# A change to a kernel

A Trainium2 kernel in Tile for eight cores. Each change is traced through the code before it is run; then its result is given, and at the end why.

## The inputs

From the reference program:

~~~python
D_MODEL = 1024
BATCH = 1
SEQ = 256
DEPTH = 1
N_HEADS_A = 8
HEAD_DIM = 64
WIDTH_A = N_HEADS_A * HEAD_DIM
IDX_HEADS = 8
IDX_DIM = 64
TOPK_MAX = 256
N_HEADS_B = 8
WIDTH_B = N_HEADS_B * HEAD_DIM
N_BUCKETS = 32
MAX_DISTANCE = 128
PEER_HEADS = 8
N_KEYS = 128
N_EXPERTS = N_KEYS * N_KEYS
PEER_QDIM = 256
PEER_HALF = PEER_QDIM // 2
PEER_TOPK = 16
Q_BLOCK = 128
TOK_CHUNK = 128
EPS = 1e-6
IN_SPLIT_SIZES = (WIDTH_A, WIDTH_A, WIDTH_A,
                  IDX_HEADS * IDX_DIM, IDX_DIM, IDX_HEADS,
                  WIDTH_B, WIDTH_B, WIDTH_B,
                  D_MODEL, D_MODEL)
IN_WIDTH = 3 * WIDTH_A + IDX_HEADS * IDX_DIM + IDX_DIM + IDX_HEADS + 3 * WIDTH_B + 2 * D_MODEL
kernel_name = "hybrid_dsa_stickbreak_peer_block"
_drawn_inputs = setup_float32
def setup_float32(seed: int = 0) -> dict:
    key = jax.random.key(0)
    ks = jax.random.split(key, 20)
    D = D_MODEL
    nrm = jax.random.normal
    x = nrm(ks[0], (BATCH, SEQ, D), jnp.float32)
    c = nrm(ks[1], (BATCH, D), jnp.float32)
    w_ada = nrm(ks[2], (DEPTH, D, 6 * D), jnp.float32) * (0.5 * D ** -0.5)
    b_ada = nrm(ks[3], (DEPTH, 6 * D), jnp.float32) * 0.01
    norm1_g = 1.0 + 0.05 * nrm(ks[4], (DEPTH, D), jnp.float32)
    norm2_g = 1.0 + 0.05 * nrm(ks[5], (DEPTH, D), jnp.float32)
    w_in = nrm(ks[6], (DEPTH, D, IN_WIDTH), jnp.float32) * D ** -0.5
    rel_bias = nrm(ks[7], (N_BUCKETS, N_HEADS_A), jnp.float32) * 0.5
    w_proj_a = nrm(ks[8], (DEPTH, WIDTH_A, D), jnp.float32) * WIDTH_A ** -0.5
    w_proj_b = nrm(ks[9], (DEPTH, WIDTH_B, D), jnp.float32) * WIDTH_B ** -0.5
    w_out = nrm(ks[10], (DEPTH, D, D), jnp.float32) * D ** -0.5
    peer_wq = nrm(ks[11], (DEPTH, D, PEER_HEADS * PEER_QDIM), jnp.float32) * D ** -0.5
    peer_sub_keys = nrm(ks[12], (DEPTH, PEER_HEADS, 2, N_KEYS, PEER_HALF), jnp.float32) * PEER_HALF ** -0.5
    peer_u = nrm(ks[13], (DEPTH, N_EXPERTS, D), jnp.float32) * D ** -0.5
    peer_v = nrm(ks[14], (DEPTH, N_EXPERTS, D), jnp.float32) * PEER_HEADS ** -0.5
    final_g = 1.0 + 0.05 * nrm(ks[15], (D,), jnp.float32)
    return {"x": x, "c": c, "w_ada": w_ada, "b_ada": b_ada, "norm1_g": norm1_g, "norm2_g": norm2_g,
            "w_in": w_in, "rel_bias": rel_bias, "w_proj_a": w_proj_a, "w_proj_b": w_proj_b,
            "w_out": w_out, "peer_wq": peer_wq, "peer_sub_keys": peer_sub_keys, "peer_u": peer_u,
            "peer_v": peer_v, "final_g": final_g}
def setup_float32(seed=0):
    import zlib
    import numpy as np
    out = dict(_drawn_inputs(seed))
    spreads = {}
    factors = {'b_ada': 5.488, 'norm1_g': 4.382, 'norm2_g': 4.082, 'rel_bias': 3.143}
    for name, (base, spread) in spreads.items():
        noise = np.random.default_rng([zlib.crc32(name.encode()), seed]).standard_normal(out[name].shape)
        drawn = base * np.exp(spread * noise) if base else spread * noise
        out[name] = __import__('jax').numpy.asarray(drawn.astype(out[name].dtype))
    for name, factor in factors.items():
        out[name] = (out[name] * factor).astype(out[name].dtype)
    return out
def setup_inputs():
    return {k: jnp.asarray(v).astype(jnp.bfloat16) for k, v in setup_float32(0).items()}
~~~

## The kernel

This version passes the check below. Parts that the changes do not touch are left out, as marked.

~~~python
import math
import numpy as np
import ml_dtypes
import concourse.bass as bass
import concourse.tile as tile
from concourse import mybir
from concourse.kernels.custom_comms.mesh import (
    tile_mesh_allgather_device,
    tile_mesh_alltoall_device,
)
F32 = mybir.dt.float32
BF = mybir.dt.bfloat16
U32 = mybir.dt.uint32
AF = mybir.ActivationFunctionType
ALU = mybir.AluOpType
AX = mybir.AxisListType
GROUPS = [list(range(8))]
MESH = ("core_a", "core_b", "hbm")
D = 1024
T = 256
# ... lines 21 to 23 left out
C_QB, C_KB, C_VB, C_GA, C_GB = 2120, 2632, 3144, 3656, 4680
# ... lines 25 to 39 left out
def _constants():
    bf = ml_dtypes.bfloat16
    st = np.zeros((128, 672), np.float32)
# ... lines 43 to 55 left out
    ci = np.zeros((128, 241), np.uint32)
# ... lines 57 to 73 left out
def kernel(tc, ins, outs):
    nc = tc.nc
    PE, V, S, G = nc.tensor, nc.vector, nc.scalar, nc.gpsimd
    out = outs[0]
    def bc(ap, axis, shape):
        return ap.unsqueeze(axis).to_broadcast(list(shape))
# ... lines 80 to 83 left out
    def after(dma, ev):
        tc.add_manual_dep(
# ... lines 86 to 97 stand in the diff
    pid_v = nc.vector.partition_id()
    with (
        tc.sbuf_pool(name="keep", bufs=1) as kp,
        tc.sbuf_pool(name="arena", bufs=1) as ar,
# ... lines 102 to 108 stand in the diff
        def acc(shape, dt=F32):
            n_acc[0] += 1
            return ps.tile(shape, dt, tag="acc", bufs=4, name=f"acc{n_acc[0]}")
        def mmt(shape, dt=F32):
            n_acc[0] += 1
            return ps.tile(shape, dt, tag="mm", bufs=2, name=f"mm{n_acc[0]}")
        def trt(shape, dt=BF):
            n_acc[0] += 1
            return ps.tile(shape, dt, tag="tr", bufs=2, name=f"tr{n_acc[0]}")
        w_ada_sb = ar.tile([128, 6144], BF, name="w_ada_sb", offset=0)
# ... lines 119 to 121 left out
        st = kp.tile([128, 672], BF, name="st")
# ... lines 123 to 127 left out
        wv = w_in[0].rearrange("(k p) n -> p k n", p=128)
        nrow = wk.tile([72, 128], BF, name="nrow")
        wc = ar.tile([128, 8, 640], BF, name="wc", offset=12 * KB)
        wqi = ar.tile([128, 8, 512], BF, name="wqi", offset=22 * KB)
        wki = wk.tile([128, 8, 72], BF, name="wki")
        ident = st[:, 0:128]
        negtri = st[:, 128:256]
        rep = st[0:32, 256:384]
# ... lines 136 to 139 left out
        ones = kp.tile([128, 128], BF, name="ones")
# ... lines 141 to 149 left out
        epst = kp.tile([128, 1], F32, name="epst")
# ... lines 151 to 155 left out
        sh2, G2, gt2 = mod[:, 24:32], mod[:, 32:40], mod[:, 40:48]
        sc = wk.tile([128, 2], BF, name="sc")
        lw = []
        def ada_part(lo, n, nm):
            md_ps = mmt([128, n, 2])
            for m in range(n):
                PE.matmul(
                    md_ps[:, m, :], w_ada_sb[:, 128 * (lo + m) : 128 * (lo + m) + 128], sc[:], start=True, stop=True
                )
            ml = kp.tile([128, n], F32, name=nm + "_l")
            ev = V.tensor_reduce(ml[:], md_ps[:], AX.X, ALU.add)
            mr = kp.tile([128, 8, n], F32, name=nm + "_r")
            if nm == "md1":
                return mr, ml, ev
            tile_mesh_allgather_device(tc, mr[:], ml[:], "R p f -> S p R f", replica_groups=GROUPS, stream=nm)
            return mr, ev
        def ada_reduce(mr, lo, n):
            V.tensor_reduce(mod[:, lo : lo + n], mr[:].rearrange("p r q -> p q r"), AX.X, ALU.add)
        def ada_finish(mr, lo, n):
# ... lines 175 to 181 stand in the diff
                for _ in range(n):
                    PE.matmul(wz_ps[:], ones[:], wz[:], start=True, stop=True)
            S.activation(warm[:, 0:1], warm[:, 1:2], AF.Sigmoid)
            keep_warm(9)
            sig = wk.tile([128, 1], F32, name="sig")
            S.activation(sig[:], c_sb[:], AF.Sigmoid)
            nc.scalar.dma_start(out=nrow[24:72, :], in_=ins["b_ada"][0, :].rearrange("(k p) -> k p", p=128))
# ... lines 189 to 198 left out
            with tc.collective(replica_groups=GROUPS, shared_outs=[mr1[:]], sems=1) as cc:
                im = cc.remote_dma_broadcast_einops(mr1[:], ml1[:], remote_sem=cc.sems[0], repeat="R p f -> S p R f")
# ... lines 201 to 213 left out
                g1, g2, fg, bada = nvec[:, 0:8], nvec[:, 8:16], nvec[:, 16:24], nvec[:, 24:72]
# ... lines 215 to 234 left out
                S.activation(junk3[:], x_sb[:, 1, :], AF.Square, scale=1.0 / 32.0, accum_out=ms[:, 1:2])
                xt_pss = []
                for h in range(2):
                    xt_ps = trt([128, 4, T])
                    for k in range(4):
                        for a in range(2):
                            d0 = (4 * h + k) * 128
# ... lines 242 to 247 stand in the diff
                keep_warm(3)
                cc.wait_inc(cc.sems[0], im, acquire=[mr1[:]])
            hno = wk.tile([128, 8, 2, 32], BF, name="hno")
            dg = ar.tile([128, 2, 128], F32, name="dg", offset=72 * KB)
            wkf = ar.tile([128, 8, 64], F32, name="wkf", offset=64 * KB)
            wks = ar.tile([128, 8, 2, 64], BF, name="wks", offset=66 * KB)
# ... lines 254 to 286 left out
            for h in range(2):
                sl = slice(256 * h, 256 * h + 256)
                lw.append(nc.sync.dma_start(out=wqi[:, :, sl], in_=wv[:, :, C_QI + 256 * h : C_QI + 256 * h + 256]))
            oh = wk.tile([32, 512], BF, name="oh")
            lw.append(nc.sync.dma_start(out=oh[:], in_=oh_d[:, :]))
            rb = wk.tile([32, 8], BF, name="rb")
            lw.append(nc.sync.dma_start(out=rb[:], in_=ins["rel_bias"][:, :]))
            dy = kp.tile([128, 320], BF, name="dy")
            for j, off in enumerate((C_KA, C_KB, C_VA, C_VB, C_QA, C_QB)):
                if j in (2, 3):
                    continue
# ... lines 298 to 304 stand in the diff
                    nc.sync.dma_start(out=wc[:, :, 64 * j : 64 * j + 64], in_=wv[:, :, bass.ds(pid * 64 + off, 64)])
                )
            for d_ in lw:
                after(d_, ev_mod)
# ... lines 309 to 322 stand in the diff
                    PE.matmul(p[:], w[:, k, cols : cols + 128], hnT[:, k, :], start=(k == 0), stop=(k == 7))
                return evac(p)
            self_ = wk.tile([128, 32], F32, name="self_")
            R = ar.tile([128, 2, T], F32, name="R", offset=72 * KB)
            qi_ps = mmt([128, 4, 2, 32])
# ... lines 328 to 349 left out
            kiT = wk.tile([128, T], F32, name="kiT")
            V.tensor_tensor(kiT[:], ki_ps[:], rsb[:], ALU.mult)
# ... lines 352 to 360 stand in the diff
                    for g in range(4):
# ... lines 362 to 366 left out
            S.copy(wi[:], wi_ps[:])
            S.copy(self_[:], sel)
            for b in range(2):
                sp_ = acc([128, T])
                for g in range(4):
                    PE.matmul(
                        sp_[32 * g : 32 * g + 32, :], qiT[64 * b : 64 * b + 64, g, :], kiT[64 * b : 64 * b + 64, :],
# ... lines 374 to 386 stand in the diff
                for k in range(8):
                    PE.matmul(
                        v_ps[:, a, :], hnT[:, k, 128 * a : 128 * a + 128], wc[:, k, 128:256],
# ... lines 390 to 411 stand in the diff
        with tc.collective(replica_groups=GROUPS, shared_outs=[kr[:], qr[:], vr[:]], sems=3) as cc:
            i1 = cc.remote_dma_broadcast_einops(kr[:], kl[:], remote_sem=cc.sems[0], repeat="R p f -> S p R f")
            i2 = cc.remote_dma_broadcast_einops(qr[:], q_l[:], remote_sem=cc.sems[1], rearrange="R p S f -> S p R f")
            i3 = cc.remote_dma_broadcast_einops(vr[:], vl[:], remote_sem=cc.sems[2], repeat="R p f -> S p R f")
            ev_vs = last_ins()
# ... lines 417 to 425 stand in the diff
                    lambda p, j=j: S.activation(
# ... lines 427 to 430 left out
        gate_r = kp.tile([128, 8, 64], BF, name="gate_r")
# ... lines 432 to 466 stand in the diff
            skip_group_check=True,
        )
        for a in range(2):
            for h in range(8):
                PE.matmul(
# ... lines 472 to 477 stand in the diff
        S.activation(spf[:], zf, AF.Softplus)
        S.activation(sp[:], zf, AF.Softplus)
        spl = wk.tile([128, 2, 256], BF, name="spl")
        G.tensor_tensor(spl[:], sp[:], spf[:], ALU.subtract)
# ... lines 482 to 487 stand in the diff
        )
        aT = wk.tile([128, 2, 8, 32], BF, name="aT")
        S.activation(aT[:], z_ps[:], AF.Exp)
        yb_ps = mmt([128, 4, 32])
        for h in range(8):
            r0 = 64 * (h % 2)
            for a in range(2):
                PE.matmul(
                    yb_ps[r0 : r0 + 64, h // 2, :], vr[:, h, 128 * a + 64 : 128 * a + 128], aT[:, a, h, :],
                    start=(a == 0), stop=(a == 1),
# ... lines 498 to 518 stand in the diff
            S.activation(pe_[:, b, :], lg[:, b, :], AF.Exp, bias=nmx[:, b : b + 1], accum_out=psums[:, b : b + 1])
        prec = wk.tile([128, 2], F32, name="prec")
        V.reciprocal(prec[:], psums[:])
# ... lines 522 to 527 stand in the diff
                PE.matmul(
# ... lines 529 to 532 left out
        S.copy(pT[:, 1], pt_ps[:, 1])
        ya_ps = mmt([128, 4, 32])
        for b in range(2):
            for g in range(4):
                for a in range(2):
                    PE.matmul(
                        ya_ps[64 * b : 64 * b + 64, g, :], vr[:, 2 * g + b, 128 * a : 128 * a + 64],
                        pT[:, b, a, 32 * g : 32 * g + 32], start=(a == 0), stop=(a == 1),
# ... lines 541 to 551 stand in the diff
                V.tensor_copy(uT[:, i], ut_ps[:])
            else:
                S.copy(uT[:, i], ut_ps[:])
        hact = ar.tile([128, 16, 256], BF, name="hact", offset=16 * KB)
        def mm1_half(p, i2, ii):
            i = 2 * i2 + ii
            for k in range(8):
                PE.matmul(
                    p[:, ii, :].rearrange("p (f r t) -> p f r t", f=2, r=8), uT[:, i, k, :],
                    hn2v[:, k].rearrange("p r (f t) -> p f r t", f=2), start=(k == 0), stop=(k == 7),
                )
        def mm1(i2, now=True):
            p = (acc if i2 in (3, 4) else mmt)([128, 2, 256])
            for ii in range(2):
                mm1_half(p, i2, ii)
            if now:
                mm1_act(i2, p)
            return p
        def mm1_act(i2, p):
# ... lines 571 to 589 stand in the diff
            for n in range(8):
                for m in range(8):
                    PE.matmul(
                        po[:, m, :], wout[:, n, 128 * m : 128 * m + 128], mg[:, n, :], start=(n == 0 and m == 0),
                        stop=(n == 7), skip_group_check=True,
                    )
            x1t = wk.tile([128, 8, 32], F32, name="x1t")
            V.tensor_mul(x1t[:], po[:], bc(gt1, 2, [128, 8, 32]))
            x1 = kp.tile([128, 8, 32], F32, name="x1")
            V.tensor_add(x1[:], x1t[:], xoT[:])
            sq2 = wk.tile([128, 8, 32], BF, name="sq2")
# ... lines 601 to 607 stand in the diff
            m2_ = wk.tile([128, 32], F32, name="m2_")
            S.activation(m2_[:], p2[:], AF.Sqrt, bias=epst[:, 0:1])
            r2 = wk.tile([128, 32], F32, name="r2")
            V.reciprocal(r2[:], m2_[:])
# ... lines 612 to 632 stand in the diff
            ssend = [ar.tile([128, 8, 32], F32, name=f"ssend{f}", offset=(64 + f) * KB) for f in range(2)]
            srecv = [ar.tile([128, 8, 32], F32, name=f"srecv{f}", offset=(66 + f) * KB) for f in range(2)]
# ... lines 635 to 640 stand in the diff
                            q_ps[f][:].rearrange("p (r t) -> p r t", r=8), wq[:, k, 128 * f : 128 * f + 128], hn2v[:, k],
                            start=(k == 0), stop=(k == 7),
                        )
                    (S.copy if f else V.tensor_copy)(qhT[:, f], q_ps[f][:])
                incs = []
                for f in range(2):
                    PE.matmul(st_ps[f][:], keysT[:, f], qhT[:, f], start=True, stop=True)
                    ev_s = V.scalar_tensor_tensor(
                        ssend[f][:].bitcast(U32), st_ps[f][:].rearrange("p (s t) -> p s t", s=8).bitcast(U32),
                        0xFFFFFF80, bc(ci[:, 240:241], 1, [128, 8, 32]), ALU.bitwise_and, ALU.bitwise_or,
                    )
                    incs.append(
                        cc.remote_dma_broadcast_einops(
# ... lines 654 to 670 stand in the diff
            s_wk = ar.tile([128, 4, 128], F32, name="s_wk", offset=70 * KB)
            for f in range(2):
# ... lines 673 to 678 left out
                for h in range(2):
# ... lines 680 to 688 stand in the diff
            for h in range(2):
                s1, s2 = tv[:, 2 * h, :], tv[:, 2 * h + 1, :]
                c1 = cand[:, h, 0:64].rearrange("p (a b) -> p a b", b=4)
                V.tensor_tensor(c1, bc(s1, 2, [128, 16, 4]), bc(s2[:, 0:4], 1, [128, 16, 4]), ALU.add)
                c2 = cand[:, h, 64:112].rearrange("p (b a) -> p b a", a=4)
                V.tensor_tensor(c2, bc(s2[:, 4:16], 2, [128, 12, 4]), bc(s1[:, 0:4], 1, [128, 12, 4]), ALU.add)
# ... lines 695 to 710 left out
            G.tensor_scalar(ncv[:], cv[:, :, 0], -1.0, None, ALU.mult)
            pk = wk.tile([128, 3, 32], F32, name="pk")
            gs = wk.tile([128, 2], F32, name="gs")
# ... lines 714 to 721 stand in the diff
            V.tensor_scalar(abu[:, 1], cvu, 15, None, ALU.bitwise_and)
            ab = wk.tile([128, 2, 32], BF, name="ab")
            V.tensor_copy(ab[:], abu[:])
            o1 = ar.tile([128, 2, 2, 8, 32], BF, name="o1", offset=68 * KB)
# ... lines 726 to 751 left out
            grecv = [ar.tile([128, 8, 256], BF, name=f"grecv{h}", offset=(8 + 4 * h) * KB) for h in range(2)]
# ... lines 753 to 758 left out
            def mk_mul(eng, oh_, sl, n):
                eng.tensor_tensor(oh_, oh_, bc(pkb[:, 2, sl], 2, [128, n, 128, 2]), ALU.mult)
            def mk_g(f, q, eng):
                gp = (trt if (f, q) in ((1, 2), (1, 3)) else acc)([128, 4, 128], F32)
                for tt in range(4):
                    t = 4 * q + tt
                    PE.matmul(gp[:, tt, :], ohB[f][:, t // 2, :, t % 2], ohA[f][:, t // 2, :, t % 2], start=True, stop=True)
# ... lines 766 to 772 stand in the diff
                    mk_eq(ohB[f][:, sh], 1, sl, 4)
                    mk_eq(ohA[f][:, sh], 0, sl, 4)
                    mk_mul(V, ohA[f][:, sh], sl, 4)
                def g_send(f):
                    incg.append(
                        cc.remote_dma_broadcast_einops(
# ... lines 779 to 815 stand in the diff
                    hv = hact[:, i, 128 * f : 128 * f + 128].rearrange("p (r t) -> p r t", r=8)
                    V.tensor_tensor(hv, gv, hv, ALU.mult)
                cc.wait_inc(cc.sems[0], incg[0], acquire=[grecv[0][:]])
                for i in range(16):
                    mk_coef(0, i)
                    mm2(0, i, 0, 8)
                    if i == 3:
                        oh_step(1, 1)
                        mk_g(1, 2, S)
# ... lines 825 to 885 stand in the diff
~~~

## The check

Each version is built for the chip and then run in the instruction-level simulator with its race detector on. The run must end, and the outputs must be finite and agree with the reference within bounds. A version can fail by a data race, a semaphore race, a deadlock, NaN or inf, wrong values, a read of memory that it has not written, or a refusal by the build. The simulator fills memory that was never written with NaN and refuses most reads of bytes that still belong to an earlier tile. Tile gives a tile its slot at its first write; tiles of one tag take their slots in the order in which the code first writes them, while other ready work may be reordered; a deadlock over slots is found when the kernel is built.

## Change 1, to the kernel above

~~~diff
--- before.py
+++ after.py
@@ -86,12 +86,13 @@
             dma.ins, ev if isinstance(ev, str) else ev.ins.name,
             mybir.DependencyInfo(mybir.DependencyClass.Sync, mybir.DependencyReason.DATA), reason="pace",
         )
+    ET = mybir.EngineType
     st_np, oh_np, ci_np, dy_np = _constants()
     st_d = nc.inline_tensor(st_np, "cst_bf")
     oh_d = nc.inline_tensor(oh_np, "cst_oh")
     ci_d = nc.inline_tensor(ci_np, "cst_u32")
     dy_d = nc.inline_tensor(dy_np, "cst_dyn")
-    bias_d = nc.dram_tensor("bias_scratch", [8, 32, 512], BF)
+    bias_d = nc.dram_tensor("bias_scratch", [8, 32, 288], BF)
     x, c = ins["x"], ins["c"]
     w_in, w_ada = ins["w_in"], ins["w_ada"]
     pid = nc.sync.partition_id()
@@ -102,7 +103,7 @@
         tc.sbuf_pool(name="arena2", bufs=1) as ar2,
         tc.sbuf_pool(name="work", bufs=1) as wk,
         tc.psum_pool(name="ps", bufs=1) as ps,
-        tc.manual_schedule(engines={mybir.EngineType.SP}),
+        tc.manual_schedule(engines={ET.SP, ET.PE, ET.DVE, ET.Activation}),
     ):
         KB = 1024
         n_acc = [0]
@@ -175,7 +176,6 @@
             ada_reduce(mr, lo, n)
             V.tensor_mul(mod[:, lo : lo + n], mod[:, lo : lo + n], mA[:, lo : lo + n])
             V.tensor_add(mod[:, lo : lo + n], mod[:, lo : lo + n], mB[:, lo : lo + n])
-        ET = mybir.EngineType
         with tc.manual_schedule(engines={ET.PE, ET.DVE, ET.Activation, ET.Pool}):
             wz_ps = acc([128, 512])
             def keep_warm(n):
@@ -242,6 +242,7 @@
                             PE.transpose(xt_ps[:, k, 128 * a : 128 * a + 128], x_sb[:, a, d0 : d0 + 128], ident)
                     xt_pss.append(xt_ps)
                 S.copy(xT[:, 0:4, :], xt_pss[0][:])
+                keep_warm(4)
                 rstd = wk.tile([128, 2], F32, name="rstd")
                 G.tensor_scalar(rstd[:], ms[:], EPS, None, ALU.add)
                 G.tensor_tensor(rstd[:], rstd[:], mhalf[:, 0:2], ALU.pow)
@@ -298,7 +299,7 @@
                 lw.append(
                     nc.sync.dma_start(out=wc[:, :, 64 * j : 64 * j + 64], in_=wv[:, :, bass.ds(pid * 64 + off, 64)])
                 )
-            lw.append(nc.sync.dma_start(out=st[:, 128:672], in_=st_d[:, 128:672]))
+            lw.append(nc.sync.dma_start(out=st[:, 128:416], in_=st_d[:, 128:416]))
             lw.append(nc.sync.dma_start(out=dy[:], in_=dy_d[bass.ds(pid * 128, 128), :]))
             for j, off in ((2, C_VA), (3, C_VB)):
                 lw.append(
@@ -309,14 +310,15 @@
             causneg = dy[0:32, 0:256]
             strictneg = dy[:, 256:320].rearrange("p (a t) -> p a t", a=2)
             bulk = list(lw)
-            def bulk_load(out_ap, in_ap):
+            def bulk_load(out_ap, in_ap, depth=3):
                 d_ = nc.sync.dma_start(out=out_ap, in_=in_ap)
-                after(d_, bulk[-3])
+                after(d_, bulk[-depth])
                 bulk.append(d_)
                 return d_
             for h in range(2):
-                sl = slice(2048 + 2048 * h, 4096 + 2048 * h)
-                bulk_load(w_ada_sb[:, sl], w_ada[0, :, sl])
+                sl = slice(2048 + 1536 * h, 3584 + 1536 * h)
+                bulk_load(w_ada_sb[:, sl], w_ada[0, :, sl], depth=5)
+            bulk_load(wc[:, :, 384:640], wv[:, :, bass.ds(pid * 256 + C_GA, 256)], depth=4)
             def proj_T(w, cols, evac):
                 p = acc([128, T])
                 for k in range(8):
@@ -352,9 +354,6 @@
             V.tensor_scalar(kiT[:], kiT[:], kib[:, 0:1], None, ALU.add)
             bd_ps = mmt([8, 512])
             PE.matmul(bd_ps[:], rb[:], oh[:], start=True, stop=True)
-            bd = wk.tile([8, 512], BF, name="bd")
-            S.copy(bd[:], bd_ps[:])
-            nc.sync.dma_start(out=bias_d[:, :, :], in_=bc(bd[:], 1, [8, 32, 512]))
             wi_ps = mmt([128, 2])
             for k in range(8):
                 for j in range(2):
@@ -374,13 +373,16 @@
                         start=True, stop=True,
                     )
                 V.tensor_scalar(R[:, b, :], sp_[:], 0.0, wi[:, b : b + 1], ALU.max, ALU.mult)
+            bd = wk.tile([8, 288], BF, name="bd")
+            V.tensor_copy(bd[:], bd_ps[:, bass.ds(224 - pid_v * 32, 288)])
+            nc.sync.dma_start(out=bias_d[:, :, :], in_=bc(bd[:], 1, [8, 32, 288]))
             kl = kp.tile([128, 256], BF, name="kl")
             ev_k = proj_T(wc, 0, lambda p: S.copy(kl[:], p[:]))
             sc_ps = mmt([32, T])
             for b in range(2):
                 PE.matmul(sc_ps[:], self_[:], R[:, b, :], start=(b == 0), stop=(b == 1))
             q_l = kp.tile([128, 8, 32], BF, name="q_l")
-            proj_T(wc, 256, lambda p: S.mul(q_l[:].rearrange("p a t -> p (a t)"), p[:], 0.125))
+            ev_q = proj_T(wc, 256, lambda p: S.mul(q_l[:].rearrange("p a t -> p (a t)"), p[:], 0.125))
             vl = kp.tile([128, 256], BF, name="vl")
             v_ps = acc([128, 2, 128])
             for a in range(2):
@@ -390,22 +392,21 @@
                         start=(k == 0), stop=(k == 7),
                     )
             S.copy(vl[:].rearrange("p (a n) -> p a n", a=2), v_ps[:])
-        after(bulk_load(wc[:, :, 384:640], wv[:, :, bass.ds(pid * 256 + C_GA, 256)]), ev_k)
         wpab = ar.tile([128, 2, 4, D], BF, name="wpab", offset=32 * KB)
-        def load_wp(j, nm):
-            for h in range(2):
-                bulk_load(
-                    wpab[:, j, 2 * h : 2 * h + 2],
-                    ins[nm][0].rearrange("(k p) n -> p k n", p=128)[:, 2 * h : 2 * h + 2],
-                )
-        load_wp(1, "w_proj_b")
+        def load_wp(j, nm, h, ev=None):
+            d_ = bulk_load(
+                wpab[:, j, 2 * h : 2 * h + 2], ins[nm][0].rearrange("(k p) n -> p k n", p=128)[:, 2 * h : 2 * h + 2]
+            )
+            if ev is not None:
+                after(d_, ev)
+        load_wp(1, "w_proj_b", 0, ev_k)
         bias = wk.tile([128, 2, 256], BF, name="bias")
         for g in range(4):
-            src = bass.AP(
-                tensor=bias_d, offset=(255 + 32768 * g) - pid * 32, ap=[[511, 32], [16384, 2], [1, 256]]
-            )
+            src = bass.AP(tensor=bias_d, offset=31 + 18432 * g, ap=[[287, 32], [9216, 2], [1, 256]])
             nc.sync.dma_start(out=bias[32 * g : 32 * g + 32], in_=src)
-        load_wp(0, "w_proj_a")
+        load_wp(1, "w_proj_b", 1, ev_q)
+        load_wp(0, "w_proj_a", 0)
+        load_wp(0, "w_proj_a", 1)
         kr = ar.tile([128, 8, 256], BF, name="kr", offset=24 * KB)
         vr = ar.tile([128, 8, 256], BF, name="vr", offset=28 * KB)
         qr = kp.tile([128, 8, 32], BF, name="qr")
@@ -417,9 +418,17 @@
             cc.wait_inc(cc.sems[0], i1, acquire=[kr[:]])
             cc.wait_inc(cc.sems[1], i2, acquire=[qr[:]])
             cc.wait_inc(cc.sems[2], i3, acquire=[vr[:]])
+        works = [wk.tile([32, T], F32, name=f"work{i}") for i in range(2)]
+        V.tensor_add(works[0][:], sc_ps[:], causneg)
+        def topk(lo, hi):
+            for r in range(lo, hi):
+                m8 = wk.tile([32, 8], F32, name="m8", bufs=2)
+                V.max(m8[:], works[r % 2][:])
+                V.match_replace(works[1 - r % 2][:], m8[:], works[r % 2][:], -3.0e38)
+        topk(0, 3)
         gate_l = kp.tile([128, 8, 2, 32], BF, name="gate_l")
         with tc.manual_schedule(engines={mybir.EngineType.PE}):
-            mr2, _ = ada_part(16, 32, "md2")
+            mr2, _ = ada_part(16, 24, "md2")
             for j in range(2):
                 proj_T(
                     wc, 384 + 128 * j,
@@ -432,35 +441,24 @@
         tile_mesh_alltoall_device(
             tc, gate_r[:], gate_l[:].rearrange("p a j t -> p a (j t)"), replica_groups=GROUPS, stream="gate"
         )
-        work0 = wk.tile([32, T], F32, name="work0")
-        work1 = wk.tile([32, T], F32, name="work1")
-        V.tensor_add(work0[:], sc_ps[:], causneg)
-        cur, nxt = work0, work1
-        for r in range(8):
-            m8 = wk.tile([32, 8], F32, name="m8", bufs=2)
-            V.max(m8[:], cur[:])
-            V.match_replace(nxt[:], m8[:], cur[:], -3.0e38)
-            cur, nxt = nxt, cur
+        topk(3, 8)
+        cur = works[0]
         maskb = wk.tile([32, T], BF, name="maskb")
         V.tensor_scalar(maskb[:], cur[:], -2.0e38, NEG, ALU.is_gt, ALU.mult)
-        ada_finish(mr2, 16, 32)
+        ada_finish(mr2, 16, 24)
         wout = ar.tile([128, 8, D], BF, name="wout", offset=48 * KB)
         wov = ins["w_out"][0].rearrange("(k p) n -> p k n", p=128)
         for h in range(4):
             bulk_load(wout[:, 2 * h : 2 * h + 2], wov[:, 2 * h : 2 * h + 2])
         keys = wk.tile([128, 2, 128], BF, name="keys")
-        bulk_load(keys[:], ins["peer_sub_keys"][0, bass.ds(pid, 1)].rearrange("h c n q -> n (h c) q"))
+        ci = kp.tile([128, 241], U32, name="ci")
         wq = ar.tile([128, 8, 256], BF, name="wq", offset=76 * KB)
-        bulk_load(wq[:], ins["peer_wq"][0].rearrange("(k p) n -> p k n", p=128)[:, :, bass.ds(pid * 256, 256)])
-        ci = kp.tile([128, 241], U32, name="ci")
-        after(nc.sync.dma_start(out=ci[:], in_=ci_d[:, :]), bulk[-3])
         uv = ins["peer_u"][0].rearrange("(i p) d -> p i d", p=128)
-        u_t = []
-        for q in range(8):
-            ut = ar2.tile([128, 2, D], BF, name=f"u{q}", offset=4 * q * KB)
-            if q < 5:
-                bulk_load(ut[:], uv[:, 2 * q : 2 * q + 2, :])
-            u_t.append(ut)
+        u_t = [ar2.tile([128, 2, D], BF, name=f"u{q}", offset=4 * q * KB) for q in range(8)]
+        def load_u(q):
+            return bulk_load(u_t[q][:], uv[:, 2 * q : 2 * q + 2, :])
+        for q in range(3):
+            load_u(q)
         z_ps = acc([128, 2, 8, 32])
         PE.matmul(
             z_ps[:].rearrange("p a h t -> p (a h t)"), ident, bc(strictneg, 2, [128, 2, 8, 32]), start=True, stop=False,
@@ -472,6 +470,17 @@
                     z_ps[:, a, h, :], kr[64:128, h, 128 * a : 128 * a + 128], qr[64:128, h, :],
                     start=False, stop=False, skip_group_check=True,
                 )
+        lg = acc([128, 2, T])
+        PE.matmul(lg[:], ident, bias[:], start=True, stop=False, skip_group_check=True)
+        for b in range(2):
+            PE.matmul(lg[:, b, :], rep, causneg, start=False, stop=False, skip_group_check=True)
+        for b in range(2):
+            for g in range(4):
+                h = 2 * g + b
+                PE.matmul(
+                    lg[32 * g : 32 * g + 32, b, :], qr[0:64, h, :], kr[0:64, h, :],
+                    start=False, stop=False, skip_group_check=True,
+                )
         sp = wk.tile([128, 2, 256], BF, name="sp")
         zf = z_ps[:].rearrange("p a h t -> p a (h t)")
         spf = wk.tile([128, 2, 256], F32, name="spf")
@@ -482,6 +491,10 @@
         PE.matmul(zf[:, 0], negtri, sp[:, 0], start=False, stop=False, skip_group_check=True)
         PE.matmul(zf[:, 0], negoneb[:], sp[:, 1], start=False, stop=False, skip_group_check=True)
         PE.matmul(zf[:, 1], negtri, sp[:, 1], start=False, stop=False, skip_group_check=True)
+        for b in range(2):
+            PE.matmul(lg[:, b, :], rep, maskb[:], start=False, stop=True, skip_group_check=True)
+        nmx = wk.tile([128, 2], F32, name="nmx")
+        V.tensor_reduce(nmx[:], lg[:], AX.X, ALU.max, negate=True)
         PE.matmul(
             z_ps[:].rearrange("p a h t -> p (a h t)"), ident, spl[:].rearrange("p a t -> p (a t)"),
             start=False, stop=True, skip_group_check=True,
@@ -498,21 +511,13 @@
                 )
         ybT = wk.tile([128, 4, 32], BF, name="ybT")
         S.copy(ybT[:], yb_ps[:])
-        lg = acc([128, 2, T])
-        PE.matmul(lg[:], ident, bias[:], start=True, stop=False, skip_group_check=True)
-        for b in range(2):
-            PE.matmul(lg[:, b, :], rep, causneg, start=False, stop=False, skip_group_check=True)
-        for b in range(2):
-            for g in range(4):
-                h = 2 * g + b
-                PE.matmul(
-                    lg[32 * g : 32 * g + 32, b, :], qr[0:64, h, :], kr[0:64, h, :],
-                    start=False, stop=False, skip_group_check=True,
-                )
-        for b in range(2):
-            PE.matmul(lg[:, b, :], rep, maskb[:], start=False, stop=True, skip_group_check=True)
-        nmx = wk.tile([128, 2], F32, name="nmx")
-        V.tensor_reduce(nmx[:], lg[:], AX.X, ALU.max, negate=True)
+        gate_v = gate_r[:].rearrange("p r (j t) -> p (r j) t", j=2)
+        def merge(src, j, p):
+            for n in range(8):
+                for k in range(4):
+                    PE.matmul(p[:, n, :], wpab[:, j, k, 128 * n : 128 * n + 128], src[:, k, :], start=(k == 0), stop=(k == 3))
+        pb_ps = mmt([128, 8, 32])
+        mb = wk.tile([128, 8, 32], F32, name="mb")
         pe_ = wk.tile([128, 2, T], BF, name="pe_")
         psums = wk.tile([128, 2], F32, name="psums")
         for b in range(2):
@@ -522,6 +527,7 @@
         pdg = wk.tile([128, 2, 128], BF, name="pdg")
         for b in range(2):
             V.tensor_scalar(pdg[:, b, :], ident, prec[:, b : b + 1], None, ALU.mult)
+        merge(ybT, 1, pb_ps)
         pt_ps = acc([128, 2, 2, 128])
         for b in range(2):
             for a in range(2):
@@ -541,11 +547,12 @@
                     )
         yaT = wk.tile([128, 4, 32], BF, name="yaT")
         V.tensor_copy(yaT[:], ya_ps[:])
+        V.tensor_mul(mb[:], pb_ps[:], gate_v[:, 8:16])
         hn2a = ar.tile([128, 8, 256], BF, name="hn2a", offset=24 * KB)
         hn2v = hn2a[:].rearrange("p r (k t) -> p k r t", k=8)
         uT = kp.tile([128, 16, 8, 128], BF, name="uT")
         def u_transpose(i, eng):
-            ut_ps = (acc if i % 3 == 2 else trt)([128, 8, 128], BF)
+            ut_ps = (acc if i in (2, 5) else trt)([128, 8, 128], BF)
             for k in range(8):
                 PE.transpose(ut_ps[:, k, :], u_t[i // 2][:, i % 2, 128 * k : 128 * k + 128], ident)
             if eng is V:
@@ -571,19 +578,10 @@
             S.activation(hact[:, 2 * i2 : 2 * i2 + 2, :], p[:], AF.Gelu)
         with tc.manual_schedule(engines={mybir.EngineType.PE, mybir.EngineType.DVE, mybir.EngineType.Activation}):
             S.activation(warm[:, 0:1], psums[:, 0:1], AF.Sqrt)
-            pb_ps = acc([128, 8, 32])
             pa_ps = acc([128, 8, 32])
-            gate_v = gate_r[:].rearrange("p r (j t) -> p (r j) t", j=2)
-            mb = wk.tile([128, 8, 32], F32, name="mb")
             ma = wk.tile([128, 8, 32], F32, name="ma")
             mg = wk.tile([128, 8, 32], BF, name="mg")
-            for src, j, p in ((ybT, 1, pb_ps), (yaT, 0, pa_ps)):
-                for n in range(8):
-                    for k in range(4):
-                        PE.matmul(
-                            p[:, n, :], wpab[:, j, k, 128 * n : 128 * n + 128], src[:, k, :], start=(k == 0), stop=(k == 3)
-                        )
-            V.tensor_mul(mb[:], pb_ps[:], gate_v[:, 8:16])
+            merge(yaT, 0, pa_ps)
             V.tensor_mul(ma[:], pa_ps[:], gate_v[:, 0:8])
             V.tensor_add(mg[:], ma[:], mb[:])
             po = acc([128, 8, 32])
@@ -601,7 +599,6 @@
             S.activation(sq2[:], x1[:], AF.Square)
             x1g = wk.tile([128, 8, 32], F32, name="x1g")
             V.tensor_mul(x1g[:], x1[:], bc(G2, 2, [128, 8, 32]))
-            u_transpose(0, V)
             p2 = mmt([128, 32])
             for k in range(8):
                 PE.matmul(p2[:], ones[:], sq2[:, k, :], start=(k == 0), stop=(k == 7))
@@ -612,21 +609,23 @@
             V.tensor_mul(x1g[:], x1g[:], bc(r2[:], 1, [128, 8, 32]))
             hn2 = kp.tile([128, 8, 32], BF, name="hn2")
             ev_h = V.tensor_add(hn2[:], x1g[:], bc(sh2, 2, [128, 8, 32]))
-            keysT = wk.tile([128, 2, 128], BF, name="keysT")
-            kt_ps = mmt([128, 2, 128], BF)
-            for j in range(2):
-                PE.transpose(kt_ps[:, j, :], keys[:, j, :], ident)
-            S.copy(keysT[:], kt_ps[:])
-            for i in range(1, 8):
+            after(
+                bulk_load(wq[:], ins["peer_wq"][0].rearrange("(k p) n -> p k n", p=128)[:, :, bass.ds(pid * 256, 256)]),
+                ev_h,
+            )
+            after(
+                bulk_load(keys[:], ins["peer_sub_keys"][0, bass.ds(pid, 1)].rearrange("h c n q -> n (h c) q")), ev_h
+            )
+            after(load_u(3), ev_h)
+            bulk_load(ci[:], ci_d[:, :])
+            load_u(4)
+            for i in range(6):
                 u_transpose(i, S if i % 2 == 1 else V)
             with tc.collective(replica_groups=GROUPS, shared_outs=[hn2a[:]], sems=1) as cc:
                 ih = cc.remote_dma_broadcast_einops(
                     hn2a[:], hn2[:].rearrange("p k t -> p (k t)"), remote_sem=cc.sems[0], repeat="R p f -> S p R f"
                 )
                 cc.wait_inc(cc.sems[0], ih, acquire=[hn2a[:]])
-            for q in range(5, 7):
-                d_ = bulk_load(u_t[q][:], uv[:, 2 * q : 2 * q + 2, :])
-                after(d_, ev_h)
             identf = wk.tile([128, 128], F32, name="identf")
             G.tensor_copy(identf[:], ident)
             qhT = ar.tile([128, 2, 256], BF, name="qhT", offset=72 * KB)
@@ -635,6 +634,12 @@
             q_ps = [acc([128, 256]), mmt([128, 256])]
             st_ps = [acc([128, 256]), mmt([128, 256])]
             with tc.collective(replica_groups=GROUPS, shared_outs=[srecv[0][:], srecv[1][:]], sems=2) as cc:
+                mm1(0)
+                keysT = wk.tile([128, 2, 128], BF, name="keysT")
+                kt_ps = trt([128, 2, 128])
+                for j in range(2):
+                    PE.transpose(kt_ps[:, j, :], keys[:, j, :], ident)
+                V.tensor_copy(keysT[:], kt_ps[:])
                 for f in range(2):
                     for k in range(8):
                         PE.matmul(
@@ -654,17 +659,22 @@
                             srecv[f][:], ssend[f][:], remote_sem=cc.sems[f], rearrange="R p S f -> S p R f"
                         )
                     )
-                for i in range(8, 12):
-                    u_transpose(i, V if i % 2 == 1 else S)
-                mm1(0)
+                for q in range(5, 8):
+                    after(load_u(q), ev_s)
+                bulk_load(st[:, 416:672], st_d[:, 416:672])
+                u_transpose(6, V)
+                u_transpose(7, S)
+                p1 = mm1(1, now=False)
                 for f in range(2):
                     cc.wait_inc(cc.sems[f], incs[f], acquire=[srecv[f][:]])
             vv = ins["peer_v"][0].rearrange("(i p) d -> p i d", p=128)
-            after(bulk_load(u_t[7][:], uv[:, 14:16, :]), ev_s)
+            wg2 = ar.tile([128, 1024], BF, name="wg2", offset=12 * KB)
             v_t = []
             for q in range(8):
                 vt = ar.tile([128, 2, D], BF, name=f"v{q}", offset=(32 + 4 * q) * KB)
-                after(bulk_load(vt[:], vv[:, 2 * q : 2 * q + 2, :]), ev_s)
+                bulk_load(vt[:], vv[:, 2 * q : 2 * q + 2, :])
+                if q == 0:
+                    bulk_load(wg2[:], w_ada[0, :, 5120:6144])
                 v_t.append(vt)
             s_ps = [acc([128, 2, 128]) for _ in range(2)]
             tv = wk.tile([128, 4, 16], F32, name="tv")
@@ -680,9 +690,11 @@
                     V.match_replace(s_wk[:, 2 * h + f, :], tv[:, 2 * h + f, 0:8], s_ps[f][:, h, :], -3.0e38)
                 for h in range(2):
                     V.max(tv[:, 2 * h + f, 8:16], s_wk[:, 2 * h + f, :])
-            for i in range(12, 16):
-                u_transpose(i, S)
-            mm1_p = [mm1(i, now=False) for i in range(1, 5)]
+            u_transpose(8, S)
+            u_transpose(9, S)
+            p2 = mm1(2, now=False)
+            u_transpose(10, S)
+            u_transpose(11, S)
             S.activation(warm[:, 3:4], warm[:, 2:3], AF.Exp)
             tiu = wk.tile([128, 64], U32, name="tiu")
             cand = ar.tile([128, 2, 112], F32, name="cand", offset=74 * KB)
@@ -714,8 +726,11 @@
             ge = wk.tile([128, 2, 16], F32, name="ge")
             for h in range(2):
                 S.activation(ge[:, h, :], cv[:, h, :], AF.Exp, bias=ncv[:, h : h + 1], accum_out=gs[:, h : h + 1])
-            for i in range(1, 5):
-                mm1_act(i, mm1_p[i - 1])
+            mm1_act(1, p1)
+            mm1_act(2, p2)
+            mm1(3)
+            u_transpose(12, S)
+            u_transpose(13, S)
             abu = wk.tile([128, 2, 32], U32, name="abu")
             cvu = cv[:].rearrange("p h k -> p (h k)").bitcast(U32)
             V.tensor_scalar(abu[:, 0], cvu, 4, 15, ALU.logical_shift_right, ALU.bitwise_and)
@@ -766,7 +781,8 @@
                 dst = gsend[f][:].rearrange("p s (i t) -> p s i t", t=16)[:, :, :, 4 * q : 4 * q + 4]
                 src = gp[:].rearrange("p t (s i) -> p s i t", s=8)
                 return S.copy(dst, src) if eng is S else V.tensor_copy(dst, src)
-            with tc.collective(replica_groups=GROUPS, shared_outs=[grecv[0][:], grecv[1][:]], sems=2) as cc:
+            mr3 = kp.tile([128, 8, 8], F32, name="md3_r")
+            with tc.collective(replica_groups=GROUPS, shared_outs=[grecv[0][:], grecv[1][:], mr3[:]], sems=3) as cc:
                 incg = []
                 def oh_step(f, b):
                     sl, sh = slice(8 * f + 4 * b, 8 * f + 4 * b + 4), slice(4 * b, 4 * b + 4)
@@ -779,37 +795,57 @@
                             grecv[f][:], gsend[f][:], remote_sem=cc.sems[f], rearrange="R p S f -> S p R f"
                         )
                     )
+                p4 = mm1(4, now=False)
+                p5 = mmt([128, 2, 256])
+                mm1_half(p5, 5, 0)
                 oh_step(0, 0)
                 mk_g(0, 0, S)
                 mk_g(0, 1, S)
+                mm1_act(4, p4)
+                u_transpose(14, S)
+                mm1_half(p5, 5, 1)
                 oh_step(0, 1)
-                p5 = mmt([128, 2, 256])
-                mm1_half(p5, 5, 0)
                 mk_g(0, 2, S)
-                oh_step(1, 0)
                 mk_g(0, 3, S)
                 g_send(0)
-                mm1_half(p5, 5, 1)
                 mm1_act(5, p5)
+                u_transpose(15, S)
+                md3_ps = mmt([128, 8, 2])
+                for m in range(8):
+                    PE.matmul(md3_ps[:, m, :], wg2[:, 128 * m : 128 * m + 128], sc[:], start=True, stop=True)
+                oh_step(1, 0)
+                ml3 = kp.tile([128, 8], F32, name="md3_l")
+                V.tensor_reduce(ml3[:], md3_ps[:], AX.X, ALU.add)
+                inc3 = cc.remote_dma_broadcast_einops(
+                    mr3[:], ml3[:], remote_sem=cc.sems[2], repeat="R p f -> S p R f"
+                )
                 mm1(6)
                 mk_g(1, 0, S)
                 mk_g(1, 1, S)
                 mm1(7)
                 x1s = wk.tile([128, 2, 256], BF, name="x1s")
-                x1f = x1[:].rearrange("p k t -> p (k t)")
-                G.tensor_copy(x1s[:, 0], x1f)
-                G.tensor_tensor(x1s[:, 1], x1f, x1s[:, 0], ALU.subtract)
+                x1h = wk.tile([128, 256], F32, name="x1h")
+                for f in range(2):
+                    G.tensor_copy(
+                        x1h[:, 128 * f : 128 * f + 128].rearrange("p (h q t) -> p h q t", h=4, q=2),
+                        x1[:, :, 16 * f : 16 * f + 16].rearrange("p (q h) t -> p h q t", h=4),
+                    )
+                G.tensor_copy(x1s[:, 0], x1h[:])
+                G.tensor_tensor(x1s[:, 1], x1h[:], x1s[:, 0], ALU.subtract)
                 coef = hact
                 f_ps = [acc([128, 2, 256]) for _ in range(4)]
                 fs_ps = mmt([128, 256])
                 for j in range(2):
                     PE.matmul(fs_ps[:], ident, x1s[:, j], start=(j == 0), stop=False, skip_group_check=True)
+                chunk = (0, 4, 1, 5, 2, 6, 3, 7)
                 def mm2(f, i, lo, hi):
-                    for m in range(lo, hi):
+                    for sl in range(lo, hi):
+                        m = chunk[sl]
                         PE.matmul(
-                            f_ps[m // 2][:, m % 2, 128 * f : 128 * f + 128], v_t[i // 2][:, i % 2, 128 * m : 128 * m + 128],
-                            coef[:, i, 128 * f : 128 * f + 128], start=(f == 0 and i == 0 and m % 2 == 0), stop=(i == 15),
-                            skip_group_check=True,
+                            f_ps[sl // 2][:, sl % 2, 128 * f : 128 * f + 128],
+                            v_t[i // 2][:, i % 2, 128 * m : 128 * m + 128],
+                            coef[:, i, 128 * f : 128 * f + 128], start=(f == 0 and i == 0 and sl % 2 == 0),
+                            stop=(i == 15), skip_group_check=True,
                         )
                 def mk_coef(f, i):
                     gv = grecv[f][:].rearrange("p r (i t) -> p i r t", i=16)[:, i]
@@ -825,61 +861,93 @@
                         mk_g(1, 3, S)
                         g_send(1)
                 cc.wait_inc(cc.sems[1], incg[1], acquire=[grecv[1][:]])
+                cc.wait_inc(cc.sems[2], inc3, acquire=[mr3[:]])
+        ada_finish(mr3, 40, 8)
         S.activation(warm[:, 1:2], hact[:, 15, 0:1], AF.Square)
         S.activation(warm[:, 1:2], warm[:, 1:2], AF.Sqrt)
-        parts = ((0, 6), (6, 8))
+        parts = ((0, 0, 8), (1, 0, 6), (1, 6, 8))
+        offs = (64 * KB, 66 * KB, 67 * KB + 512)
         fsend, frecv = [], []
-        for n_, (lo, hi) in enumerate(parts):
-            fsend.append(ar.tile([128, 8, hi - lo, 32], BF, name=f"fsend{n_}", offset=(64 + 3 * n_) * KB))
-            frecv.append(ar.tile([128, 8, 32 * (hi - lo)], BF, name=f"frecv{n_}", offset=(68 + 3 * n_) * KB))
-        with tc.collective(replica_groups=GROUPS, shared_outs=[frecv[0][:], frecv[1][:]], sems=2) as cc:
-            incs = []
-            for n_, (lo, hi) in enumerate(parts):
-                for i in range(16):
-                    if n_ == 0:
-                        mk_coef(1, i)
-                    mm2(1, i, lo, hi)
-                for m in range(lo, hi):
-                    src = f_ps[m // 2][:, m % 2, :].rearrange("p (f s t) -> p f s t", f=2, s=8)
-                    dst = fsend[n_][:, :, m - lo, :].rearrange("p s (f t) -> p f s t", f=2)
-                    if m % 2 == 0:
-                        S.activation(dst, src, AF.Copy, scale=gt2[:, m : m + 1])
-                    else:
-                        V.tensor_scalar(dst, src, gt2[:, m : m + 1], None, ALU.mult)
-                incs.append(
-                    cc.remote_dma_broadcast_einops(
-                        frecv[n_][:], fsend[n_][:].rearrange("p s m t -> p s (m t)"), remote_sem=cc.sems[n_],
-                        rearrange="R p S f -> S p R f",
-                    )
-                )
-            for n_ in range(2):
-                cc.wait_inc(cc.sems[n_], incs[n_], acquire=[frecv[n_][:]])
-        for n_, (lo, hi) in enumerate(parts):
+        for n_, (f, lo, hi) in enumerate(parts):
+            fsend.append(ar.tile([128, 8, hi - lo, 16], BF, name=f"fsend{n_}", offset=offs[n_]))
+            frecv.append(ar.tile([128, 8, 16 * (hi - lo)], BF, name=f"frecv{n_}", offset=4 * KB + offs[n_]))
+        def f_send(n_, cc, sem):
+            f, lo, hi = parts[n_]
+            for sl in range(lo, hi):
+                m = chunk[sl]
+                src = f_ps[sl // 2][:, sl % 2, 128 * f : 128 * f + 128].rearrange("p (s t) -> p s t", s=8)
+                dst = fsend[n_][:, :, sl - lo, :]
+                if sl % 2 == 0:
+                    S.activation(dst, src, AF.Copy, scale=gt2[:, m : m + 1])
+                else:
+                    V.tensor_scalar(dst, src, gt2[:, m : m + 1], None, ALU.mult)
+            return cc.remote_dma_broadcast_einops(
+                frecv[n_][:], fsend[n_][:].rearrange("p s m t -> p s (m t)"), remote_sem=sem,
+                rearrange="R p S f -> S p R f",
+            )
+        def f_sum(n_):
+            f, lo, hi = parts[n_]
             for r in range(8):
                 PE.matmul(
-                    fs_ps[:, 32 * lo : 32 * hi], ident, frecv[n_][:, r, :], start=False,
+                    fs_ps[:, 128 * f + 16 * lo : 128 * f + 16 * hi], ident, frecv[n_][:, r, :], start=False,
                     stop=(r == 7), skip_group_check=True,
                 )
-        sq3 = wk.tile([128, 8, 32], BF, name="sq3")
-        S.activation(sq3[:].rearrange("p k t -> p (k t)"), fs_ps[:], AF.Square)
-        x2g = wk.tile([128, 8, 32], BF, name="x2g")
-        V.tensor_mul(x2g[:], fs_ps[:].rearrange("p (k t) -> p k t", k=8), bc(fg, 2, [128, 8, 32]))
-        s3_ps = mmt([128, 1])
-        for k in range(8):
-            for q in range(4):
-                PE.matmul(s3_ps[32 * q : 32 * q + 32, :], sq3[:, k, :], ones[:, 0:1], start=(k == 0), stop=(k == 7))
-        r3 = wk.tile([128, 2], F32, name="r3")
-        S.activation(r3[:, 0:1], s3_ps[:], AF.Sqrt, bias=epst[:, 0:1])
-        V.reciprocal(r3[:, 1:2], r3[:, 0:1])
-        o_ps = trt([128, 2, 128])
-        for q in range(4):
-            for h in range(2):
-                PE.transpose(o_ps[32 * q : 32 * q + 32, h, :], x2g[:, 2 * q + h, :], ident)
-        o_l = kp.tile([128, 256], BF, name="o_l")
-        V.tensor_scalar(o_l[:], o_ps[:].rearrange("p a b -> p (a b)"), r3[:, 1:2], None, ALU.mult)
-        o_all = ar.tile([128, 8, 256], BF, name="o_all", offset=72 * KB)
-        tile_mesh_allgather_device(tc, o_all[:], o_l[:], "R p f -> S p R f", replica_groups=GROUPS)
-        ov = out[0].rearrange("(r t) (q d) -> q t r d", t=32, q=4)
-        for q in range(4):
-            eng = nc.sync if q % 2 == 0 else nc.scalar
-            eng.dma_start(out=ov[q], in_=o_all[32 * q : 32 * q + 32, :, :])
+        o_all = [ar.tile([32, 8, 512], BF, name=f"o_all{f}", offset=(0 if f == 0 else 72) * KB) for f in range(2)]
+        ov = out[0].rearrange("(r f t) (q d) -> f q t r d", f=2, t=16, q=2)
+        fg_v = fg.rearrange("p (q h) -> p h q", h=4)
+        def final(f, cc):
+            fs = fs_ps[:, 128 * f : 128 * f + 128]
+            sq3 = wk.tile([128, 4, 2, 32], BF, name=f"sq3{f}")
+            S.activation(sq3[:], bc(fs.rearrange("p (h c) -> p h c", h=4), 2, [128, 4, 2, 32]), AF.Square)
+            x2g = wk.tile([128, 4, 2, 16], BF, name=f"x2g{f}")
+            V.tensor_mul(
+                x2g[:], fs.rearrange("p (h q t) -> p h q t", h=4, q=2), bc(fg_v, 3, [128, 4, 2, 16])
+            )
+            s3_ps = mmt([32, 1])
+            for h in range(4):
+                sqf = sq3[:, h].rearrange("p e c -> p (e c)")
+                for q in range(2):
+                    PE.matmul(
+                        s3_ps[:], sqf[:, 16 * q : 16 * q + 32], ones[:, 0:1], start=(h == 0 and q == 0),
+                        stop=(h == 3 and q == 1),
+                    )
+            r3 = wk.tile([32, 2], F32, name=f"r3{f}")
+            S.activation(r3[:, 0:1], s3_ps[:], AF.Sqrt, bias=epst[0:32, 0:1])
+            V.reciprocal(r3[:, 1:2], r3[:, 0:1])
+            o_ps = trt([32, 4, 128])
+            for h in range(4):
+                PE.transpose(o_ps[:, h, :], x2g[:, h].rearrange("p q t -> p (q t)"), ident)
+            o_l = kp.tile([32, 4, 128], BF, name=f"o_l{f}")
+            V.tensor_scalar(o_l[:, 0:2], o_ps[:, 0:2], r3[:, 1:2], None, ALU.mult)
+            S.activation(o_l[:, 2:4], o_ps[:, 2:4], AF.Copy, scale=r3[:, 1:2])
+            inc = cc.remote_dma_broadcast_einops(
+                o_all[f][:], o_l[:].rearrange("p h d -> p (h d)"), remote_sem=cc.sems[3 + f], repeat="R p f -> S p R f"
+            )
+            cc.wait_inc(cc.sems[3 + f], inc, acquire=[o_all[f][:]])
+            for q in range(2):
+                eng = nc.sync if f == 0 or q == 0 else nc.scalar
+                eng.dma_start(out=ov[f, q], in_=o_all[f][16 * q : 16 * q + 16, :, :])
+        for i in range(16):
+            mk_coef(1, i)
+        with tc.collective(
+            replica_groups=GROUPS, shared_outs=[frecv[0][:], frecv[1][:], frecv[2][:], o_all[0][:], o_all[1][:]], sems=5
+        ) as cc:
+            inc0 = f_send(0, cc, cc.sems[0])
+            for i in range(11):
+                mm2(1, i, 0, 6)
+            cc.wait_inc(cc.sems[0], inc0, acquire=[frecv[0][:]])
+            f_sum(0)
+            for i in range(11, 14):
+                mm2(1, i, 0, 6)
+            final(0, cc)
+            for i in range(14, 16):
+                mm2(1, i, 0, 6)
+            inc1 = f_send(1, cc, cc.sems[1])
+            for i in range(16):
+                mm2(1, i, 6, 8)
+            inc2 = f_send(2, cc, cc.sems[2])
+            cc.wait_inc(cc.sems[1], inc1, acquire=[frecv[1][:]])
+            cc.wait_inc(cc.sems[2], inc2, acquire=[frecv[2][:]])
+            f_sum(1)
+            f_sum(2)
+            final(1, cc)
~~~

### Trace

1. Hunks in order.
 - bias_scratch is 288 wide. The outer manual schedule covers SP, PE, DVE and ACT. `keep_warm(4)` is added.
 - st is loaded as 128:416. The w_ada tail becomes two 1536-column pieces, and the gate columns of wc load earlier.
 - bd is copied by Vector at a pid_v offset. load_wp is split in halves.
 - topk is split 0..3 and 3..8. md2 covers 24 blocks.
 - lg moves ahead of the softplus chain. pb_ps moves to tag mm, and its merge moves up.
 - wq, keys, u3, ci and u4 load after ev_h. The transposes and mm1 calls are spread out.
 - wg2 at 12 KB, md3 and mr3 are added, with a third semaphore.
 - x1h and `chunk` reorder the columns. The final stage is split by token half: three fsend/frecv pairs, two o_all, five semaphores.

2. Bias indices. bd holds old columns 224-32·pid+c for c in 0..287. For pid 0 that is 224..511, for pid 7 it is 0..287; both lie in the 512 of bd_ps. The read `offset=31 + 18432 * g, ap=[[287, 32], [9216, 2], [1, 256]]` gives, for row t, column 31-t+j. That is old column 255-32·pid-t+j, which is what the removed AP gave. Strides: 32·288 = 9216, twice that 18432. The largest column is 31+255 = 286. The copy reads fp32 PSUM in one bank and writes bf16 SBUF, legal for Vector. The DRAM write is coded before the reads, on the same SP stream.

3. Does bd_ps outlive its mm slot? Tag mm: bd_ps, wi_ps, sc_ps. sc_ps can take wi_ps's slot, released by `S.copy(wi[:], wi_ps[:])`, coded before. bd's copy is on Vector after the two R writes and depends on PE work already coded. PE waits there for Vector's R writes and ScalarE's copies, and nothing on Vector before that copy needs sc_ps. No cycle.

4. Is part of st read before it is written? Columns 416:672 now arrive after ev_s. The printed early readers are ident 0:128, negtri 128:256 and rep 256:384; `sel`, a [128,32] operand, would fit 384:416, but its definition is left out. The late half would suit the one-hot compares in mk_eq, also left out. No printed line reads the late half early.

5. w_ada coverage: md2 runs blocks 16..39, columns 2048..5119, and the two pieces cover 2048..3583 and 3584..5119. md3 takes 5120..6143 from wg2. `ada_finish(mr2, 16, 24)` and `ada_finish(mr3, 40, 8)` fill mod 16..47, and gt2 = mod 40:48 is first read in f_send, after the second call.

6. topk parity: r=0 goes works[0] to works[1], r=7 goes back to works[0], so `cur = works[0]` is right. sc_ps is released by the tensor_add, before md2_ps needs a slot beyond its own.

7. lg and z_ps. Each fills one bank of 512 fp32 and opens with a start=True matmul over the whole bank; all later ones accumulate. Mask matmuls wait for topk(3,8) on Vector, which needs nothing from lg. Vector then runs ada_finish(mr2), waiting for an allgather whose PE source is coded earlier, so no loop across cores. The mm order is yb_ps, pb_ps, ya_ps: ya takes yb's slot after `S.copy(ybT[:], yb_ps[:])`, coded before. pb is released at the mb multiply, before p2.

8. Middle of the kernel. The mm order is p2 (norm), mm1(0), q_ps[1], st_ps[1], p1, p2. q_ps[1] and st_ps[1] have printed evacuations before p1. p1 and p2 then hold both slots until `mm1_act(1, p1)`. The next printed mm write, p5, comes after; mm1(3) and mm1(4) use acc. If the left-out lines between 695 and 710 write an mm tile, a stall would appear, but that cannot be seen. Transposes: 0..5 use u0..u2, loaded before ev_h; 6 and 7 use u3; 8 and 9 use u4; 10..15 use u5..u7, loaded after ev_s. Each mm1(i) follows transposes 2i and 2i+1; for p5 the second half (uT 11) was done earlier. keys and ci are loaded after ev_h, and no line before ev_h waits for them.

9. PSUM in the gather: p4, gp, gp are three acc tiles, and p4 is released by mm1_act(4) before f_ps. p5 is released before md3_ps needs more than its own slot. mm1(6), mm1(7), then fs_ps, rotate two slots with immediate evacuation. fs_ps keeps one to the end, leaving one for the two s3_ps.

10. wg2 overlap. wg2 is 12..14 KB; grecv[1] is 12..16 KB and is named in shared_outs at entry, before the md3 matmuls inside the block. Can a peer write over wg2 while PE reads it? grecv[1] follows wg2 on the same arena bytes, and a release depends on all accessors, md3 included, so the readiness of grecv[1] must wait for md3. Could that hang? PE reaches md3 through mk_g(0,0..3), u_transpose(15) and p5. These need Vector one-hots and ACT copies into gsend, none of which waits for g_send(0)'s arrival; the first arrival wait comes after. So each core reaches md3, and the sends then proceed. How early the block claims its outputs is not printed; this is the riskiest place.

11. Column order. x1h index 128f+32h+16q+t takes chunk 4q+h. `chunk = (0, 4, 1, 5, 2, 6, 3, 7)` at slot 2h+q gives 4q+h: slot 0 gives 0, slot 3 gives 5, slot 7 gives 7. f_ps, gt2 and fsend use the same slot. f_sum writes 128f+16·lo onward: 0:128, 128:224, 224:256, with frecv widths 128, 96, 32. They match.

12. has_written. f_ps starts only at f=0, i=0, even sl; odd slots and the f=1 columns find their bits clear and overwrite, as the Trainium skill's PSUM page describes. fs_ps opens with start over all 256 columns, so f_sum adds. f_send(0) reads f=0 columns while mm2(1) writes the same banks: the reads are coded first and the same-bank pair is serialised by Tile, which the page's collision rule requires.

13. final. sq3 duplicates c; slices 0:32 and 16:48 summed over h and q give, on both 16-row halves, the sum over eight chunks. x2g multiplies by fg at 4q+h. The transpose leaves row (q,t), column h·128+d, so feature 512q+128h+d, as `ov` expects with d=512. Token r·32+16f+t agrees. o_ps is read by Vector and ACT in one bank, again serialised. r3 has 32 partitions, as do its users.

14. Arena: frecv 68..70, 70..71.5, 71.5..72 KB; fsend 64..66, 66..67.5, 67.5..68; o_all 0..8 and 72..80. No overlap among live printed tiles. The gsend offsets are left out; a release would order them. kp and wk growth is a few KiB, and the total cannot be formed.

15. Waits inside the final block: sems[0] and sems[3] are waited for after every core has issued the matching send, and each send depends only on earlier code. Five semaphores, five distinct increments.

16. Weighing. No certain fault appears. Ranked risks: wg2 under grecv[1], closed by the release depending on md3's reads; unseen PSUM or space use in left-out lines. The forecast is that the version will pass.

Verdict before the run: it passes the check (chance of passing: 70 in 100).

### Result

The version passed the check.

## Why change 1 passed

A near version deadlocked:

~~~text
concourse.bass_interp.DeadlockException: Deadlock detected!
Tile grecv0_1313 (needed by I-1319, InstRemoteDMABroadcastHostgenTriggerAnt from kernel.py::783) is waiting for a slot of tag 'offset=8192 bytes=4096 bufs=1 align_bytes=32' of pool 'arena' (bufs=1); live tiles on the bytes of that tag's free slots: w_ada_sb_115.
Tile gsend0_1311 (needed by I-1329, InstTensorCopy from kernel.py::782) is waiting for a slot of tag 'offset=0 bytes=4096 bufs=1 align_bytes=32' of pool 'arena' (bufs=1); live tiles on the bytes of that tag's free slots: w_ada_sb_115.
[cut]
~~~

From that version to this one (the hunks that bear on the fault; 7 others are left out):

~~~diff
--- before.py
+++ after.py
@@ -669,4 +669,5 @@
                     cc.wait_inc(cc.sems[f], incs[f], acquire=[srecv[f][:]])
             vv = ins["peer_v"][0].rearrange("(i p) d -> p i d", p=128)
+            wg2 = ar.tile([128, 1024], BF, name="wg2", offset=12 * KB)
             v_t = []
             for q in range(8):
@@ -674,5 +675,5 @@
                 bulk_load(vt[:], vv[:, 2 * q : 2 * q + 2, :])
                 if q == 0:
-                    bulk_load(w_ada_sb[:, 5120:6144], w_ada[0, :, 5120:6144])
+                    bulk_load(wg2[:], w_ada[0, :, 5120:6144])
                 v_t.append(vt)
             s_ps = [acc([128, 2, 128]) for _ in range(2)]
@@ -794,16 +796,28 @@
                         )
                     )
+                p4 = mm1(4, now=False)
+                p5 = mmt([128, 2, 256])
+                mm1_half(p5, 5, 0)
                 oh_step(0, 0)
                 mk_g(0, 0, S)
                 mk_g(0, 1, S)
-                mm1(4)
+                mm1_act(4, p4)
+                u_transpose(14, S)
+                mm1_half(p5, 5, 1)
                 oh_step(0, 1)
                 mk_g(0, 2, S)
                 mk_g(0, 3, S)
                 g_send(0)
-                u_transpose(14, S)
+                mm1_act(5, p5)
                 u_transpose(15, S)
+                md3_ps = mmt([128, 8, 2])
+                for m in range(8):
+                    PE.matmul(md3_ps[:, m, :], wg2[:, 128 * m : 128 * m + 128], sc[:], start=True, stop=True)
                 oh_step(1, 0)
-                mm1(5)
+                ml3 = kp.tile([128, 8], F32, name="md3_l")
+                V.tensor_reduce(ml3[:], md3_ps[:], AX.X, ALU.add)
+                inc3 = cc.remote_dma_broadcast_einops(
+                    mr3[:], ml3[:], remote_sem=cc.sems[2], repeat="R p f -> S p R f"
+                )
                 mm1(6)
                 mk_g(1, 0, S)
@@ -848,14 +862,14 @@
                         g_send(1)
                 cc.wait_inc(cc.sems[1], incg[1], acquire=[grecv[1][:]])
-        mr3, _ = ada_part(40, 8, "md3")
+                cc.wait_inc(cc.sems[2], inc3, acquire=[mr3[:]])
         ada_finish(mr3, 40, 8)
         S.activation(warm[:, 1:2], hact[:, 15, 0:1], AF.Square)
         S.activation(warm[:, 1:2], warm[:, 1:2], AF.Sqrt)
         parts = ((0, 0, 8), (1, 0, 6), (1, 6, 8))
-        offs = (64, 66, 68)
+        offs = (64 * KB, 66 * KB, 67 * KB + 512)
         fsend, frecv = [], []
         for n_, (f, lo, hi) in enumerate(parts):
-            fsend.append(ar.tile([128, 8, hi - lo, 16], BF, name=f"fsend{n_}", offset=offs[n_] * KB))
-            frecv.append(ar.tile([128, 8, 16 * (hi - lo)], BF, name=f"frecv{n_}", offset=(5 + offs[n_]) * KB))
+            fsend.append(ar.tile([128, 8, hi - lo, 16], BF, name=f"fsend{n_}", offset=offs[n_]))
+            frecv.append(ar.tile([128, 8, 16 * (hi - lo)], BF, name=f"frecv{n_}", offset=4 * KB + offs[n_]))
         def f_send(n_, cc, sem):
             f, lo, hi = parts[n_]
~~~

The easiest break was the late third part of the modulation. The near version loads its weights into `w_ada_sb[:, 5120:6144]` and reads them in `ada_part(40, 8, "md3")`, coded after the whole gather block. `w_ada_sb` is 6144 × 2 = 12288 bytes at offset 0, so it stays live over 0 to 12 KB until then. The printed part of the message names two tiles that want those bytes: gsend0 at offset 0 and grecv0 at 8192, both blocked by `w_ada_sb_115`. The likely rest of the cycle comes from the code: PE is in manual order, so the md3 matmuls stand behind `mm2(0, i, 0, 8)`, which needs `mk_coef(0, i)`, which reads grecv0, which needs gsend0.

Here `wg2 = ar.tile([128, 1024], BF, name="wg2", offset=12 * KB)` takes the late columns. The last printed reads of `w_ada_sb` are then the md2 matmuls, far ahead of the gather. `wg2` covers 12 to 14 KB, under grecv[1] (12 to 16 KB), but `PE.matmul(md3_ps[:, m, :], wg2[...` is coded before the send that fills grecv[1], `g_send(1)`, and waits for no arrival in this block. The rule, from the message: a tile gets its bytes only when the live tile on them is released.

On a chip. No chip run of this version is shown, and a pass in the simulator leaves that open.

The trace in hindsight. Step 10 came nearest: it traced `wg2` under grecv[1]. Its closing that readiness "must wait for md3" rested on a guess at how the block claims outputs; the run settles that no deadlock or race followed. The trace missed the larger point, that moving md3 off `w_ada_sb` frees 0 to 12 KB for gsend0 and grecv0; step 5 only checked the columns.

Step 15 is false: "are waited for after every core has issued the matching send". `cc.wait_inc` executes nothing by default; later accesses of the acquired buffers wait, such as the matmuls of `f_sum(0)`, and peers may send later.

Steps 4, 8, 14 and 16 leaned on left-out lines; the pass settles the late `st` half, the unseen mm tiles and the space.

To carry over. When a late load and read keep an early arena tile live, list every tile placed on its bytes and check that the last read, in the engine's fixed order, does not stand behind work that needs those tiles.
